# A change to a kernel

A Trainium2 kernel in raw Bass. Each change is traced through the code before it is run; then its result is given, and at the end why.

## The inputs

From the reference program:

~~~python
D_MODEL = 1024
BATCH = 1
SEQ = 1024
DEPTH = 2
N_META = 16
GRID_W = 64
N_MIXERS = 3
RMS_EPS = 1e-6
NA_HEADS = 16
NA_HEAD_DIM = D_MODEL // NA_HEADS
WIN_H = 8
WIN_W = 16
COL_QBLOCK = WIN_W
COL_KBLOCK = 2 * WIN_W
GQA_Q_HEADS = 16
GQA_KV_HEADS = 4
GQA_HEAD_DIM = D_MODEL // GQA_Q_HEADS
Q_BLOCK = 128
ROPE_THETA = 10000.0
ML_HEADS = 4
ML_QK_DIM = D_MODEL // (2 * ML_HEADS)
ML_V_DIM = D_MODEL // ML_HEADS
ML_CHUNK = 64
FFN_RAW = -(-8 * D_MODEL // 3)
FFN_HIDDEN = -(-FFN_RAW // 256) * 256
kernel_name = 'hybrid_natten_gqa_mlstm_encoder'
_drawn_inputs = setup_inputs
def setup_inputs(seed: int = 0) -> dict:
    key = jax.random.key(seed)
    ks = jax.random.split(key, 24)
    f32 = jnp.float32
    n_a = len(range(0, DEPTH, N_MIXERS))
    n_b = len(range(1, DEPTH, N_MIXERS))
    n_c = len(range(2, DEPTH, N_MIXERS))
    def w(k, shape, fan_in):
        return jax.random.normal(k, shape, f32) * (fan_in ** -0.5)
    def gain(k, shape):
        return 1.0 + 0.05 * jax.random.normal(k, shape, f32)
    gqa_cols = (GQA_Q_HEADS + 2 * GQA_KV_HEADS) * GQA_HEAD_DIM
    ml_cols = 2 * ML_HEADS * ML_QK_DIM + 2 * ML_HEADS * ML_V_DIM + 4 * ML_HEADS
    ib = 0.1 * jax.random.normal(ks[15], (n_c, 2, ML_HEADS), f32)
    fb = jnp.linspace(3.0, 6.0, ML_HEADS, dtype=f32) + 0.1 * jax.random.normal(ks[16], (n_c, 2, ML_HEADS), f32)
    c_gate_bias = jnp.stack([ib[:, 0], fb[:, 0], ib[:, 1], fb[:, 1]], axis=1)
    return {
        'x': jax.random.normal(ks[0], (BATCH, SEQ, D_MODEL), f32),
        'meta_tokens': jax.random.normal(ks[1], (N_META, D_MODEL), f32),
        'norm_mix': gain(ks[2], (DEPTH, D_MODEL)),
        'norm_ffn': gain(ks[3], (DEPTH, D_MODEL)),
        'norm_final': gain(ks[4], (D_MODEL,)),
        'a_w_qkv': w(ks[5], (n_a, D_MODEL, 3 * D_MODEL), D_MODEL),
        'a_rel_bias': 0.5 * jax.random.normal(ks[6], (n_a, NA_HEADS, 2 * WIN_H - 1, 2 * WIN_W - 1), f32),
        'a_meta_bias': 0.1 * jax.random.normal(ks[7], (n_a, NA_HEADS, N_META), f32),
        'a_w_o': w(ks[8], (n_a, D_MODEL, D_MODEL), D_MODEL),
        'b_w_qkv': w(ks[9], (n_b, D_MODEL, gqa_cols), D_MODEL),
        'b_q_norm': gain(ks[10], (n_b, GQA_HEAD_DIM)),
        'b_k_norm': gain(ks[11], (n_b, GQA_HEAD_DIM)),
        'b_w_o': w(ks[12], (n_b, D_MODEL, D_MODEL), D_MODEL),
        'c_w_in': w(ks[13], (n_c, D_MODEL, ml_cols), D_MODEL),
        'c_gate_bias': c_gate_bias,
        'c_out_norm': gain(ks[14], (n_c, ML_HEADS * ML_V_DIM)),
        'c_w_o': w(ks[17], (n_c, ML_HEADS * ML_V_DIM, D_MODEL), ML_HEADS * ML_V_DIM),
        'ffn_w1': w(ks[18], (DEPTH, D_MODEL, FFN_HIDDEN), D_MODEL),
        'ffn_w3': w(ks[19], (DEPTH, D_MODEL, FFN_HIDDEN), D_MODEL),
        'ffn_w2': w(ks[20], (DEPTH, FFN_HIDDEN, D_MODEL), FFN_HIDDEN),
    }
def setup_inputs(seed=0):
    import zlib
    import numpy as np
    out = dict(_drawn_inputs(seed))
    spreads = {}
    factors = {'norm_mix': 3.271, 'a_meta_bias': 8.0, 'b_q_norm': 8.0, 'b_k_norm': 8.0}
    for name, (base, spread) in spreads.items():
        noise = np.random.default_rng([zlib.crc32(name.encode()), seed]).standard_normal(out[name].shape)
        drawn = base * np.exp(spread * noise) if base else spread * noise
        out[name] = __import__('jax').numpy.asarray(drawn.astype(out[name].dtype))
    for name, factor in factors.items():
        out[name] = (out[name] * factor).astype(out[name].dtype)
    return out
~~~

## The kernel

This version passes the check below. Parts that the changes do not touch are left out, as marked.

~~~python
from contextlib import ExitStack
import numpy as np
import concourse.bass as bass
from concourse import mybir
from concourse.alu_op_type import AluOpType as ALU
F32 = mybir.dt.float32
F32R = mybir.dt.float32r
BF16 = mybir.dt.bfloat16
ACT = mybir.ActivationFunctionType
AX = mybir.AxisListType
P = 128
D = 1024
KC = D // P
GRID = 1024
META = 16
T = GRID + META
NB = 3
CW = 348
TP = NB * CW
BANKS = [(NB, CW), (2, 512)]
TOK = [TP, GRID]
TW = 9 * P
ROWS, COLS = 16, 64
HR = ROWS // 2
CB = 16
NJ = COLS // CB
# ... lines 27 to 31 left out
SN = (WR + 1) * WC
KN = (ROWS + 2) * COLS
HD = 64
NH = 16
NPAIR = NH // 2
TILES = 18
VF = 5
# ... lines 39 to 45 stand in the diff
FIT = HID // (2 * P)
EPS = 1e-6
NEG = 1e30
NG = 4
GH = NH // NG
QB = 512
NBP = GH * GRID // (2 * QB)
# ... lines 53 to 88 left out
def build(nc, A, C, out):
    es = ExitStack()
    with es:
        def sem(name):
            return es.enter_context(nc.semaphore(name))
# ... lines 94 to 101 left out
        PS = es.enter_context(nc.psum_tensor("PS", [P, 8, 512], F32))
        D0, D1 = 0, 3
# ... lines 104 to 107 left out
        rstd = sb("rstd", [P, TP], F32)
        ssq = sb("ssq", [P, TP], F32)
        ident = sb("ident", [P, P], F32)
        ones = sb("ones", [P, P], F32)
        gains = sb("gains", [P, 5, KC], F32)
        gnb = sb("gnb", [P, 2], F32)
        ssx = sb("ssx", [P, 9], F32)
        ssv = sb("ssv", [P, 9], F32)
        ssy = sb("ssy", [P, 9], F32)
        sst = sb("sst", [P, 9], F32)
# ... lines 118 to 138 left out
        with ExitStack() as st_h:
            h = sb("h", [P, KC, TP], F32, st_h)
            with ExitStack() as st:
                xt = sb("xt", [P, 9, D], F32, st)
                sq_in = sb("sq_in", [P, 2, TP], F32, st)
# ... lines 144 to 271 left out
        s_gt = sem("gains_transposed")
        s_const = sem("gains_ready")
# ... lines 274 to 278 left out
        s_df = sem("group_read")
# ... lines 280 to 282 left out
        s_uh = sem("u_hi_made")
        s_ur = sem("u_ready")
        s_acc = sem("squares_added")
        s_ssq = sem("squares_summed")
        s_st = sem("stat_done")
        s_rt = sem("root_taken")
# ... lines 289 to 299 stand in the diff
        s_gh = sem("g_hi_made")
        s_gr = sem("g_ready")
        s_hsp = sem("h_spilled")
        s_hld = sem("h_loaded")
        s_osp = sem("gqa_o_lo_spilled")
        s_old = sem("o_lo_loaded")
# ... lines 306 to 317 left out
        G_NA, G_GQ = 1, 45
# ... lines 319 to 328 left out
        w_qkv, w_qkv_b = kview(A["a_w_qkv"][0]), kview(A["b_w_qkv"][0])
# ... lines 330 to 334 left out
        x_g = A["x"][0].rearrange("(r c) d -> r c d", c=COLS)
# ... lines 336 to 404 left out
        s_xr = [sem(f"up_raw{i}_loaded") for i in range(RAWS)]
# ... lines 406 to 423 left out
        def _(sp):
            def fetch(n, slot, src):
                if not (isinstance(n, int) and n < 2):
                    sp.wait_ge(s_wrd, n - 1)
                if len(src.shape) == 4:
                    dst = wraw[:, slot, :].rearrange("p (k s c) -> p k s c", s=2, c=HD)
                    sp.dma_start(dst[:, :, 0, :], src[:, :, 0, :]).then_inc(s_rawk[slot], 16)
                    sp.dma_start(dst[:, :, 1, :], src[:, :, 1, :]).then_inc(s_raw[slot], 16)
                    return
                dst = wraw[:, slot, 0:src.shape[1] * P].rearrange("p (k c) -> p k c", c=P)
                sp.dma_start(dst, src).then_inc(s_raw[slot], 16)
            def fetch_chunk(n, w, c0):
                for j in range(2):
                    fetch(n + j, j, w[:, 4 * j:4 * j + 4, bass.ds(c0, P)])
            def fetch_products(l):
                w, ops, us, ul_ = [w_1[l], w_3[l]], OPS[l], U_S[l], U_L[l]
                def block_of(r, need, q, i, e, b, j):
                    sp.wait_ge(s_wrd, need)
                    sp.dma_start(rb[l][r].rearrange("p (k c) -> p k c", c=P),
                                 w[q][:, 4 * j:4 * j + 4, bass.ds(2 * P * i + (2 * P * e + P * b), P)]).then_inc(s_xr[r], 16)
                def down(r, need, i, e, d):
                    sp.wait_ge(s_wrd, need)
# ... lines 446 to 465 left out
                sp.wait_ge(s_wrd, us)
                sp.wait_ge(s_tl, 4 * l + 3)
# ... lines 468 to 484 left out
            def fetch_wo(l, m0=0):
                with sp.Fori(m0, KC) as m:
                    fetch_chunk(2 * m + U_WO[l], w_o[l], P * m)
            def load_bias(p):
                if p < 2:
                    sp.wait_ge(s_brow, 32)
                else:
                    sp.wait_ge(s_bm, 34 * (p - 1))
                for x in range(2):
                    for r in range(HR):
                        a0 = (7 if x else 11) - r
                        sp.dma_start(biasb[CB * r:CB * r + CB, p % 2, :, x, :],
# ... lines 497 to 507 stand in the diff
            fetch_chunk(6, w_qkv, P)
            load_bias(1)
            for p in range(NPAIR - 1):
                fetch_chunk(6 * p + 8, w_qkv, D + P * (p + 1))
                fetch_chunk(6 * p + 10, w_qkv, 2 * D + P * (p + 1))
                if p + 2 < NPAIR:
                    fetch_chunk(6 * p + 12, w_qkv, P * (p + 2))
                    load_bias(p + 2)
            fetch_chunk(U_WO[0], w_o[0], 0)
            sp.wait_ge(s_un, U_WO[0])
            for k in range(KC - 1):
                sp.wait_ge(s_osp0, 32 * (k + 1))
                sp.dma_start(uh[:, k, :].bitcast(F32), oh_spill[:, k, :]).then_inc(s_ox[k // 4], 16)
                sp.dma_start(ul[:, k, :].bitcast(F32), ol_spill[:, k, :]).then_inc(s_ox[k // 4], 16)
            fetch_wo(0, 1)
            fetch_products(0)
            def fetch_item(i):
                g, c = divmod(i, 3)
                if c < 2:
                    fetch_chunk(U_GQ + 2 * i, w_qkv_b, 2 * P * g + P * c)
# ... lines 528 to 530 left out
            def turn(i):
                sp.wait_ge(s_qraw, i + 1)
                if i >= 2:
                    sp.wait_ge(s_ra, i - 1)
                else:
                    sp.wait_ge(s_rs, 3)
# ... lines 537 to 550 left out
            for g in range(NG - 1):
                sp.wait_ge(s_gol, NBP * (g + 1))
                sp.dma_start(ol_spill[:, 2 * g:2 * g + 2, 0:GRID], ob2[:, :, :]).then_inc(s_osp, 16)
            sp.wait_ge(s_osp, 16 * (NG - 1))
            sp.wait_ge(s_gpv, 2 * KT * NBP * (NG - 1))
# ... lines 556 to 558 left out
            sp.wait_ge(s_gpv, 2 * KT * NBP * NG)
            sp.wait_ge(s_dacc, DADD * NBP * NG)
            for m in range(KC):
                sp.dma_start(h[:, m, :], h_spill[:, m, :]).then_inc(s_hld, 16)
            fetch_wo(1, 2)
            fetch_products(1)
            for i in range(8):
                sp.wait_ge(s_fca, i + 1)
                sp.wait_ge(s_fcb, i + 1)
# ... lines 568 to 570 left out
            for stored in s_out:
                sp.wait_ge(stored, 16 * 8 // OUTS)
        @block.gpsimd
        def _(po):
            def split(n, slot, loads, w=512):
                po.wait_ge(s_raw[slot], 16 * loads)
                if not (isinstance(n, int) and n < 2):
                    po.wait_ge(s_un, n - 1)
                nc.gpsimd.tensor_tensor(wh[:, slot, 0:w], wraw[:, slot, 0:w],
                                        ones[:, 0:1].to_broadcast([P, w]), ALU.mult).then_inc(s_whi, 1)
                po.wait_ge(s_whi, 2 * loads - 1 + slot)
                nc.gpsimd.tensor_tensor(wl[:, slot, 0:w], wraw[:, slot, 0:w],
                                        wh[:, slot, 0:w].bitcast(F32), ALU.subtract).then_inc(s_wrd, 1)
            def split_pair(n, half, w=512, kv=None):
                if kv is not None:
                    for k_loaded in s_rawk:
                        po.wait_ge(k_loaded, 16 * (kv + 1))
                split(n, 0, half + 1, w)
                split(n + 1, 1, half + 1, w)
            def split_ffn(l):
# ... lines 591 to 593 left out
                def sum_of(dst, a, b, op_, c):
                    nc.gpsimd.tensor_tensor(rb[l][dst], rb[l][a], rb[l][b], op_).then_inc(s_wsum, 1)
                    po.wait_ge(s_wsum, c)
                def lo(o, c, r):
                    slot = (o + 1) % ring
                    po.wait_ge(s_xhi, c + (x + o))
                    nc.gpsimd.tensor_tensor(wlr[l][slot], rb[l][r], whr[l][slot].bitcast(F32),
                                            ALU.subtract).then_inc(s_wrd, 1)
                def quad(o, last, c, s, r, loads):
# ... lines 603 to 605 left out
                    po.wait_ge(s_xr[r[A21]], loads)
                    if l == 0:
                        lo(o2 + 1, c, r[A21])
                        po.wait_ge(s_wrd, c + (U_S[l] + o2 + 1))
# ... lines 610 to 616 left out
                    po.wait_ge(s_wrd, c + (U_S[l] + o6))
# ... lines 618 to 620 left out
                with po.Fori(0, ITS) as i:
# ... lines 622 to 630 left out
                    lo(op(l, 1, 15 + j), c, DOWN[1][j])
                for j in range(4):
                    lo(op(l, 1, 19 + j), c, TAIL[j])
            def split_wo(l):
                with po.Fori(1, KC) as i:
                    split_pair(2 * i + U_WO[l], i + (U_WO[l] - MADE[l]) // 2)
            def split_unit(n):
# ... lines 638 to 648 stand in the diff
            nc.gpsimd.memset(mbn[:, :, :, :], NEG).then_inc(s_zero, 1)
            split_unit(4)
            split_unit(5)
            for t in (ohb[:, :].bitcast(F32), olb[:, :].bitcast(F32)):
                nc.gpsimd.memset(t, 0.0).then_inc(s_zero, 1)
            def strips(p):
                po.wait_ge(s_df, 3 * p + (G_NA + 3))
                po.wait_ge(s_vtf, VF * p)
                for cls, at_ in ((0, 8), (1, 0)):
                    nc.gpsimd.tensor_tensor(vt[:, 16 + cls, at_:at_ + META], vals[:, GRID:T],
                                            ones[:, 0:META], ALU.mult).then_inc(s_vs, 1)
                for j in range(NJ):
                    dst = vt[:, 4 * j:4 * j + 4, :].rearrange("p a (b c) -> p (a b) c", c=WC)
                    for b in range(NJ):
                        lo, hi = max(K0[j], CB * b), min(K0[j] + WC, CB * b + CB)
                        if lo < hi:
                            src = vals[:, 256 * b:256 * b + 256].rearrange("p (r c) -> p r c", c=CB)
                            nc.gpsimd.tensor_copy(dst[:, :, lo - K0[j]:hi - K0[j]],
                                                  src[:, :, lo - CB * b:hi - CB * b]).then_inc(s_vs, 1)
            def tile_bias(p, v, hd):
                n = TILES * p + 2 * v + hd
                if v == 0:
                    po.wait_ge(s_bload[p % 2], 32 * HR * (p // 2 + 1))
                if n >= 4:
                    po.wait_ge(s_sb, n - 3)
# ... lines 674 to 684 left out
            po.wait_ge(s_mbn, 2)
            po.wait_ge(s_na, 32)
            po.wait_ge(s_ur, KC)
            po.wait_ge(s_hsp, 16 * KC)
# ... lines 689 to 691 left out
            for p in range(NPAIR):
                for v in range(9):
# ... lines 694 to 696 left out
                    if p == 0 and v == 0:
                        split_unit(6)
                        po.wait_ge(s_vt0, 1)
# ... lines 700 to 706 left out
            def zero_odd():
                nc.gpsimd.memset(accp[:, :, :], 0.0).then_inc(s_z1, 1)
                po.wait_ge(s_z1, 1)
# ... lines 710 to 714 left out
                po.wait_ge(s_z1, 7)
                nc.gpsimd.tensor_copy(kx[1][0:64, T:TW], zero[0:64, 0:TW - T]).then_inc(s_z1, 1)
                po.wait_ge(s_z1, 8)
                nc.gpsimd.tensor_copy(ks[1][:, TP:TW], zero[:, 0:TW - TP]).then_inc(s_z1, 1)
                po.wait_ge(s_z1, 9)
                nc.gpsimd.tensor_scalar(kx[1][64:65, 0:GRID], zero[64:65, :], 1.0, None, ALU.add).then_inc(s_z1, 1)
                nc.gpsimd.tensor_scalar(kx[1][64:65, GRID:T], zero[64:65, 0:META], 1.0, None, ALU.add).then_inc(s_z1, 1)
            for i in range(ITEMS):
                split_pair(U_GQ + 2 * i, (U_GQ - MADE[1]) // 2 + i, kv=i // 3 if i % 3 == 2 else None)
            po.wait_ge(s_un, U_GQ + 2 * ITEMS)
# ... lines 725 to 727 left out
            po.wait_ge(s_z1, 11)
            def p_sum(n, kt):
                first = KT * n
                po.wait_ge(s_gex, 2 * (first + kt + 1))
                if kt == 1:
                    if n:
                        po.wait_ge(s_dacc, DADD * (n - 1) + 2)
                    nc.gpsimd.tensor_tensor(accp[:, :, :], pf[:, first % PB, :, :], pf[:, (first + 1) % PB, :, :],
                                            ALU.add).then_inc(s_pacc, 1)
                    return
                po.wait_ge(s_pacc, PADD * n + kt - 1)
                nc.gpsimd.tensor_tensor(accp[:, :, :], accp[:, :, :], pf[:, (first + kt) % PB, :, :],
                                        ALU.add).then_inc(s_pacc, 1)
            def o_lo(n):
                g, bp = divmod(n, NBP)
                c, half = divmod(bp, 2)
                cols = slice(QB * half, QB * half + QB)
                dst = ol[:, 2 * g + c, cols] if g == NG - 1 else ob2[:, c, cols].bitcast(F32R)
                po.wait_ge(s_goh, n + 1)
                nc.gpsimd.tensor_tensor(dst, ob2[:, c, cols], oh[:, 2 * g + c, cols].bitcast(F32),
                                        ALU.subtract).then_inc(s_gol, 1)
            def lo_part(g, part):
                par = g % 2
                po.wait_ge(s_gqh, 5 * g + (part + 1))
# ... lines 752 to 761 left out
            for g in range(NG):
                for s in range(STEPS):
# ... lines 764 to 771 left out
                    if s in L_AT and g + 1 < NG:
                        po.wait_ge(s_pacc, PADD * n + min(kt, PADD))
                        lo_part(g + 1, L_AT.index(s))
                        po.wait_ge(s_gql, 5 * (g + 1) + L_AT.index(s) + 1)
# ... lines 776 to 778 left out
        def _(pe):
            def unit(n, slot, set_, xh, xl, ks_, first, last, l=0, ur=None, done=True, mixed=False):
                nb, cw = BANKS[l]
                pe.wait_ge(s_wrd, n + 1)
                for i, k in enumerate(ks_):
                    w0 = P * (k % 4)
                    a, b = wh[:, slot, w0:w0 + P], wl[:, slot, w0:w0 + P]
                    if ur is not None:
                        pe.wait_ge(s_ur, ur + k + 1)
                    for ti, (w, x) in enumerate(((a, xh), (a, xl), (b, xh))):
                        for c in range(nb):
                            mm = nc.tensor.matmul(
                                PS[:, set_ + c, 0:cw], w, x[k][:, c * cw:(c + 1) * cw],
                                start=(first and i == 0 and ti == 0),
                                stop=(last and i == len(ks_) - 1 and ti == 2), skip_group_check=mixed)
                if done:
                    mm.then_inc(s_un, 1)
            def dense(n, set_, xh, xl, need, l=0):
                pe.wait_ge(s_df, need)
                for j in range(2):
                    unit(n + j, j, set_, xh, xl, range(4 * j, 4 * j + 4), j == 0, j == 1, l)
            def chunks(t):
                return [t[:, k, :] for k in range(KC)]
            uhc, ulc = chunks(uh), chunks(ul)
            def dense_of_new_u(n, k, need, l=0, set_=D0):
                if need:
# ... lines 805 to 814 stand in the diff
                for c in range(nb):
                    mm = nc.tensor.matmul(PS[:, set_ + c, 0:cw], w, x[:, c * cw:(c + 1) * cw],
                                          start=True, stop=True)
                return mm
            def spread_first():
# ... lines 820 to 828 stand in the diff
                pe.wait_ge(s_df, G_ST[k])
                spread(D1, ones[:, :], ssq[:, :], k // 3).then_inc(s_st, 1)
            def ffn(l):
                ub, gb, us, ring = U_FF[l], G_FF[l], U_S[l], RING[l]
                nb, cw = BANKS[l]
                k0, tb, hb, db, mb = ROWS_MADE * l, QUADS * l, 8 * (ITS + 1) * l, 4 * FIT * l, ROWS_MADE * l
                uh_, ul_ = chunks(u_hi[2 * l + 1]), chunks(u_lo[2 * l + 1])
                set1, set3 = ((D0, 5), (5, D1))[l]
                dense_of_new_u(ub, 2 * l + 1, gb - 2, l, set1)
                dense(ub + 2, set3, uh_, ul_, gb, l)
                dense(ub + 4, set1, uh_, ul_, gb + 1, l)
                pe.wait_ge(s_gm, mb + 1)
                dense(ub + 6, set3, uh_, ul_, gb + 1, l)
                def product(o, x, bank, start, stop=True):
                    (xh, xl), a, b = x, whr[l][(o + 1) % ring], wlr[l][(o + 1) % ring]
                    for k in range(4):
                        for ti, (w, y) in enumerate(((a, xh), (a, xl), (b, xh))):
                            mm = nc.tensor.matmul(PS[:, bank, 0:cw], w[:, P * k:P * k + P], y[:, k, :],
                                                  start=(start and k == 0 and ti == 0),
                                                  stop=(stop and k == 3 and ti == 2), skip_group_check=True)
# ... lines 849 to 922 left out
                def tail_sets(m):
                    if m < 2:
                        pe.wait_ge(s_ha, hb + 8 * ITS + 7 + m)
                    else:
                        pe.wait_ge(s_df, gb + 1 + m)
# ... lines 928 to 965 left out
            def proj_out():
                ohc, olc = chunks(oh), chunks(ol)
                n, last = U_WO[1], NBP * NG - 1
                pe.wait_ge(s_df, G_WO[1])
                pe.wait_ge(s_old, 16 * (NG - 1))
                unit(n, 0, D0, ohc, olc, range(0, 4), True, False, 1, mixed=True)
                p_sums(last)
                unit(n + 1, 1, D0, ohc, olc, range(4, 6), False, False, 1, done=False, mixed=True)
                pe.wait_ge(s_gol, last - 1)
                unit(n + 1, 1, D0, ohc, olc, range(6, 7), False, False, 1, done=False, mixed=True)
                a, b = wh[:, 1, 3 * P:4 * P], wl[:, 1, 3 * P:4 * P]
                for half in range(2):
# ... lines 978 to 981 left out
                    for ti, (w, x) in enumerate(((a, ohc[7]), (a, olc[7]), (b, ohc[7]))):
                        mm = nc.tensor.matmul(PS[:, D0 + half, :], w, x[:, QB * half:QB * half + QB],
                                              start=False, stop=(ti == 2), skip_group_check=True)
                mm.then_inc(s_un, 1)
                dense(n + 2, D1, ohc, olc, G_WO[1], 1)
                with pe.Fori(1, KC // 2) as i:
# ... lines 988 to 1008 stand in the diff
                    pe.wait_ge(s_df, need)
                if i == 0:
                    pe.wait_ge(s_wrd, n + slot + 1)
                a, b = wh[:, slot, P * i:P * i + P], wl[:, slot, P * i:P * i + P]
                for ti, (w, x) in enumerate(((a, uhc), (a, ulc), (b, uhc))):
                    for bk in range(NB):
                        mm = nc.tensor.matmul(PS[:, D0 + bk, 0:CW], w, x[c][:, bk * CW:(bk + 1) * CW],
                                              start=(c == 0 and ti == 0), stop=(c == 7 and ti == 2),
                                              skip_group_check=True)
# ... lines 1018 to 1025 left out
            def scores(p, v):
                n = TILES * p + 2 * v
                if v == 0:
                    pe.wait_ge(s_df, G_NA + 3 * p + 1)
# ... lines 1030 to 1073 left out
            def pv(p, j):
# ... lines 1075 to 1079 left out
                if j == 4:
                    for hd in range(2):
                        r = slice(64 * hd, 64 * hd + 64)
# ... lines 1083 to 1085 left out
                o0 = 256 * (j % 2)
                parts = [(4 * j + 1, 1, 0, 256), (4 * j + 2, 2, 0, 256), (4 * j, 0, 0, 128),
                         (4 * j + 3, 3, 128, 256), (16 + j % 2, 3, 0, 128), (16 + j % 2, 0, 128, 256)]
                for i, (tile, idx, a, b) in enumerate(parts):
                    for hd in range(2):
                        r = slice(64 * hd, 64 * hd + 64)
                        mm = nc.tensor.matmul(PS[r, 5, o0 + a:o0 + b], vx[:, tile, r],
# ... lines 1093 to 1101 stand in the diff
                    def fill():
                        k = next(done)
                        if p < NPAIR - 1:
                            filler(6 * (p + 1) + k // 8 * 2, k % 8, G_NA + 3 * (p + 1) + k // 8)
                        elif k in O_FILL:
                            o_filler(O_FILL.index(k))
                    if p == 0 and v == 0:
                        pe.wait_ge(s_df, G_NA + 1)
                        unit(4, 0, D0, uhc, ulc, range(0, 4), True, False, mixed=True)
                    scores(p, v)
                    if p == 0 and v == 0:
                        unit(5, 1, D0, uhc, ulc, range(4, 8), False, True, mixed=True)
                    if v:
                        probs(p, v - 1, VF * p + min(max(2 * v - 2, 0) * 2, VF))
                    elif p:
# ... lines 1117 to 1138 left out
            def head_sums(i, bank):
# ... lines 1140 to 1142 left out
                for j in range(3 if c == 2 else 2):
                    mm = nc.tensor.matmul(PS[32 * j:32 * j + 32, bank, 0:NT[j]], selb[:, c, :],
                                          sqb[:, i % 2, QB * j:QB * j + NT[j]], start=True, stop=True,
                                          skip_group_check=True)
                mm.then_inc(s_ga, 1)
            def head_rstd(g, c, j, out_):
                k = slice(32 * j, 32 * j + 32)
                return nc.tensor.matmul(out_, bcb[k, c, :], r_gq[k, 0:NT[j]], start=True, stop=True,
                                        skip_group_check=True)
# ... lines 1152 to 1161 left out
            def qkv_item(i):
                g, c = divmod(i, 3)
                set_ = D1 if i % 2 else D0
                if i == 1:
                    pe.wait_ge(s_df, G_GQ)
                else:
                    pe.wait_ge(s_qsq, i - 1)
                for part in range(4):
                    unit(U_GQ + 2 * i + part // 2, part // 2, set_, uhc, ulc, range(2 * part, 2 * part + 2),
                         part == 0, part == 3, 0 if c == 2 else 1, done=part % 2 == 1, mixed=True)
                    if part == 1:
                        if i > 1:
                            pe.wait_ge(s_va, taken(i - 2))
                        done = 3 * max(g - 1, 0) if c < 2 else 3 * g - 1
                        if g and done:
                            pe.wait_ge(s_mt, done)
# ... lines 1178 to 1250 left out
            def p_v(s):
# ... lines 1252 to 1258 left out
                for e in range(2):
                    nc.tensor.matmul(PS[64 * e:64 * e + 64, OB[n % 2], :], vg[par][:, kt, :],
                                     pf[:, s % PB, e, :], start=(kt == 0), stop=(kt == KT - 1),
                                     skip_group_check=True).then_inc(s_gpv, 1)
# ... lines 1263 to 1320 left out
            pe.wait_ge(s_df, G_FF[1] + 10)
# ... lines 1322 to 1338 left out
        def _(act):
            def squares(k, m, buf, sem_, need):
# ... lines 1341 to 1344 left out
                nc.scalar.activation(buf[:, m % 2, 0:t], h[:, m, 0:t], ACT.Square).then_inc(s_sq, 1)
                if k == 4:
                    nc.scalar.activation(hg[:, m, :], h[:, m, 0:GRID], ACT.Copy,
                                         scale=gains[:, 4, m:m + 1]).then_inc(s_hg, 1)
                if k < 4:
                    if k == 2 and m >= 6:
                        act.wait_ge(s_un, U_GQ)
                    nc.scalar.activation(u_hi[k][:, m, 0:t], h[:, m, 0:t], ACT.Copy,
                                         scale=gains[:, k, m:m + 1]).then_inc(s_uh, 1)
            def root(k):
                act.wait_ge(s_df, G_ST[k] + 1)
                t = TOK[k // 3]
                nc.scalar.activation(ssq[:, 0:t], rstd[:, 0:t], ACT.Sqrt).then_inc(s_rt, 1)
            def ffn(l):
# ... lines 1359 to 1408 left out
                for k in range(KC):
                    for e in range(2):
                        dst = ((b11_, b12_), (b21_, b22_))[k // 4][e]
                        nc.scalar.activation(dst[:, k % 4, :], h[:, k, cw * e:cw * e + cw], ACT.Copy,
                                             scale=gains[:, 2 * l + 1, k:k + 1]).then_inc(s_hgt, 1)
                act.wait_ge(s_df, gb + 1)
# ... lines 1415 to 1418 left out
                act.wait_ge(s_df, gb + 2)
# ... lines 1420 to 1489 left out
                for m in range(KC):
                    squares(2 * l + 2, m, sq_ffn[l], s_df, gb + 3 + m)
# ... lines 1492 to 1495 left out
            def proj_out(l):
# ... lines 1497 to 1499 left out
                for m in range(KC):
                    squares(2 * l + 1, m, sq_wo[l], s_df, G_WO[l] + m + 1)
                root(2 * l + 1)
            for i, gain in enumerate((A["norm_mix"][0], A["norm_ffn"][0], A["norm_mix"][1], A["norm_ffn"][1],
                                      A["norm_final"])):
                act.dma_start(graw[KC * i:KC * i + KC, :], gain.rearrange("(k p) -> k p", p=P)).then_inc(s_graw, 16)
# ... lines 1506 to 1530 stand in the diff
                          ).then_inc(s_brow, 16)
            act.dma_start(shifted[:, NH * ARR * EW:NH * ARR * EW + 1], ident[0:CB, P - 1:P],
# ... lines 1533 to 1539 stand in the diff
            for e in range(2):
                act.dma_start(gnb[64 * e:64 * e + 64, 0:1], A["b_q_norm"].rearrange("a (d b) -> (a d) b", b=1)).then_inc(s_gc2, 16)
            act.dma_start(gnb[0:64, 1:2], A["b_k_norm"].rearrange("a (d b) -> (a d) b", b=1)).then_inc(s_gc2, 16)
            act.wait_ge(s_zero, 5)
            def key_order(p):
                act.wait_ge(s_df, 3 * p + (G_NA + 2))
                if p >= 2:
                    act.wait_ge(s_s, TILES * (p - 1))
                kp = keys[:, p % 2, :]
                grid = kp[:, COLS:COLS + GRID].rearrange("p (r j c) -> p r j c", j=NJ, c=CB)
                nc.scalar.activation(grid, ssq[:, 0:GRID].rearrange("p (j r c) -> p r j c", j=NJ, c=CB),
                                     ACT.Copy).then_inc(s_kn, 1)
                for row in (0, ROWS + 1):
                    for c0 in (8, 32):
                        nc.scalar.activation(kp[:, COLS * row + c0:COLS * row + c0 + META],
                                             ssq[:, GRID:T], ACT.Copy).then_inc(s_kn, 1)
            def exp(p, v, hd):
# ... lines 1557 to 1559 left out
                nc.scalar.activation(pb[:, n % 4, 0:w], pb[:, n % 4, 0:w], ACT.Exp,
                                     bias=small[:, n % 4, 0:1], scale=-1.0,
                                     accum_out=small[:, n % 4, 1:2]).then_inc(s_ex, 1)
# ... lines 1563 to 1628 left out
            def take_raw(i):
# ... lines 1630 to 1639 left out
                nc.scalar.activation(banks(sqb[:, i % 2, 0:n], l), PS[:, set_:set_ + nb, 0:cw],
                                     ACT.Square).then_inc(s_qsq, 1)
# ... lines 1642 to 1652 left out
            def hi_part(g, par, n):
# ... lines 1654 to 1656 left out
                elif n == 1:
                    nc.scalar.activation(kx[par][0:64, 0:T], kvc[0:64, g, 0:T], ACT.Copy).then_inc(s_gs1, 1)
# ... lines 1659 to 1675 left out
            def o_hi(n, a, w):
                g, bp = divmod(n, NBP)
                c, half = divmod(bp, 2)
                cols = slice(QB * half + a, QB * half + a + w)
# ... lines 1680 to 1742 left out
            nc.scalar.activation(sst[:, 8:9], ones[:, 0:1], ACT.Sqrt).then_inc(s_rt, 1)
            act.wait_ge(s_fv, 1)
            nc.scalar.activation(ssy[:, 0:8], ssv[:, 0:8], ACT.Sqrt).then_inc(s_rt, 1)
            act.wait_ge(s_rs, 5)
            for i in range(8):
# ... lines 1748 to 1750 left out
                nc.scalar.activation(fin[:, i % OUTS, 0:512], PS[:, F_BANK[i % 4][0], :], ACT.Copy,
                                     scale=ssv[:, i:i + 1]).then_inc(s_fca, 1)
        @block.vector
        def _(dve):
# ... lines 1755 to 1768 left out
            def refine(v, y, t, n):
# ... lines 1770 to 1775 left out
                nc.vector.tensor_scalar(t, t, 1.5, None, ALU.add).then_inc(s_nw, 1)
                dve.wait_ge(s_nw, 4 * n + 4)
                return nc.vector.tensor_tensor(v, y, t, ALU.mult)
            def rsqrt(k, buf):
# ... lines 1780 to 1782 left out
                nc.vector.tensor_scalar(banks(rstd[:, 0:TOK[l]], l), PS[:, D1:D1 + nb, 0:cw], 1.0 / D, EPS,
                                        ALU.mult, ALU.add).then_inc(s_df, 1)
                if k == 2:
                    dve.wait_ge(s_df, G_GQ)
                    for j in range(3):
                        rows = slice(32 * j, 32 * j + 32)
# ... lines 1789 to 1791 left out
                refine(rstd[:, 0:TOK[l]], ssq[:, 0:TOK[l]], buf[:, 0, 0:TOK[l]], k).then_inc(s_rs, 1)
                dve.wait_ge(s_rs, k + 1)
            def add_to_h(m, set_, need_sem, need, l):
# ... lines 1795 to 1797 left out
                nc.vector.tensor_tensor(hm, PS[:, set_:set_ + nb, 0:cw], hm, ALU.add).then_inc(s_df, 1)
            def ffn(l):
# ... lines 1800 to 1806 left out
                def tt(out_, x, y, op_, sem_):
                    nc.vector.tensor_tensor(out_, x, y, op_).then_inc(sem_, 1)
# ... lines 1809 to 1875 left out
                def down(m, set_, sem_, need, done):
# ... lines 1877 to 1931 left out
                for m in range(KC):
                    down(m, at_[m % 2], *unit_sem(n, op(l, 1, 19), 4 * i + 4, m), s_df)
# ... lines 1934 to 1938 left out
            def proj_out(l):
                dve.wait_ge(s_hld, 16 * KC * (l + 1))
                for m in range(KC):
                    add_to_h(m, D1 if m % 2 else D0, s_un, U_WO[l] + 2 * m + 2, l)
                    if m:
                        add_square(2 * l + 1, m - 1, sq_wo[l])
                add_square(2 * l + 1, KC - 1, sq_wo[l])
# ... lines 1946 to 1991 stand in the diff
                dve.wait_ge(s_un, 6 * p + 2)
                if p >= 2:
                    dve.wait_ge(s_s, TILES * (p - 1))
                nc.vector.scalar_tensor_tensor(banks(q2[:, p % 2, 0:TP]), PS[:, D0:D0 + NB, 0:CW], -HD ** -0.5,
                                               banks(rstd[:, :]), op0=ALU.mult, op1=ALU.mult).then_inc(s_df, 1)
            def take_k(p):
                dve.wait_ge(s_un, 6 * p + 4)
                dve.wait_ge(s_kn, 5 * p)
                set_ = D0 if p else D1
                nc.vector.tensor_tensor(banks(ssq[:, :]), PS[:, set_:set_ + NB, 0:CW], banks(rstd[:, :]),
                                        ALU.mult).then_inc(s_df, 1)
            def take_v(p):
                dve.wait_ge(s_un, 6 * p + 6)
                dve.wait_ge(s_vs, 12 * p)
                nc.vector.tensor_tensor(banks(vals[:, :]), PS[:, D0:D0 + NB, 0:CW], banks(rstd[:, :]),
                                        ALU.mult).then_inc(s_df, 1)
# ... lines 2008 to 2090 left out
            nc.vector.tensor_copy(kx[0][0:64, T:TW], y_gq[0:64, 0:TW - T]).then_inc(s_z0, 1)
            nc.vector.tensor_copy(ks[0][:, TP:TW], y_gq[:, 0:TW - TP]).then_inc(s_z0, 1)
            dve.wait_ge(s_z0, 14)
            for a, n in ((0, QB), (QB, QB), (GRID, META)):
                nc.vector.tensor_scalar(kx[0][64:65, a:a + n], y_gq[64:65, 0:n], 1.0, None, ALU.add).then_inc(s_z0, 1)
            dve.wait_ge(s_vx, 4)
            def take_sums(i, bank):
# ... lines 2098 to 2101 left out
                nc.vector.scalar_tensor_tensor(v_gq[0:64, :], PS[0:64, bank, :], 1.0 / HD,
                                               epsx[0:64, :] if c == 0 else v_gq[0:64, :], op0=ALU.mult,
                                               op1=ALU.add).then_inc(s_va, 1)
                if c == 2:
                    nc.vector.scalar_tensor_tensor(v_gq[64:96, 0:NT[2]], PS[64:96, bank, 0:NT[2]], 1.0 / HD,
                                                   epsx[64:96, 0:NT[2]], op0=ALU.mult,
                                                   op1=ALU.add).then_inc(s_va, 1)
            def head_rsqrt(g, step):
# ... lines 2110 to 2121 left out
                elif step == 3:
                    nc.vector.tensor_scalar(v, v, 1.5, None, ALU.add).then_inc(s_cn, 1)
# ... lines 2124 to 2126 left out
            def rope(i):
# ... lines 2128 to 2137 left out
                nc.vector.tensor_tensor(a, a, b, ALU.add).then_inc(s_ra, 1)
            def scale_v(g):
                dve.wait_ge(s_qraw, 3 * g + 3)
                nc.vector.tensor_tensor(kvc[64:P, g, :], kvc[64:P, g, :], rstd[64:P, :], ALU.mult).then_inc(s_vf, 1)
# ... lines 2142 to 2193 left out
            nc.vector.tensor_copy(ident_r[:, :], ident[:, :]).then_inc(s_idr, 1)
# ... lines 2195 to 2200 left out
            def sum_last_full(n):
# ... lines 2202 to 2205 left out
                nc.vector.tensor_tensor(accd[:, :, :], pf[:, (first + KT - 3) % PB, :, :],
                                        pf[:, (first + KT - 2) % PB, :, :], ALU.add).then_inc(s_dacc, 1)
            def sum_rest(n):
                dve.wait_ge(s_dacc, DADD * n + 1)
                dve.wait_ge(s_pacc, PADD * (n + 1))
                nc.vector.tensor_tensor(accd[:, :, :], accd[:, :, :], accp[:, :, :], ALU.add).then_inc(s_dacc, 1)
                dve.wait_ge(s_dacc, DADD * n + 2)
                dve.wait_ge(s_gex, 2 * KT * (n + 1))
                nc.vector.tensor_tensor(accd[0:META, :, :], accd[0:META, :, :],
                                        pf[0:META, (KT * n + KT - 1) % PB, :, :], ALU.add).then_inc(s_dacc, 1)
            def o_part(n, part):
                g, bp = divmod(n, NBP)
                c, half = divmod(bp, 2)
                cols = slice(part * QB // 2, part * QB // 2 + QB // 2)
                a = QB * half + cols.start
                dve.wait_ge(s_sum, 2 * (n + 1))
                nc.vector.reciprocal(rcp[:, cols], PS[:, 4, cols]).then_inc(s_grcp, 1)
# ... lines 2223 to 2253 left out
            for part in range(2):
                cols = slice(QB + part * QB // 2, QB + (part + 1) * QB // 2)
# ... lines 2256 to 2327 left out
~~~

## The check

Each version is built for the chip and then run in the instruction-level simulator with its race detector on. The run must end, and the outputs must be finite and agree with the reference within bounds. A version can fail by a data race, a semaphore race, a deadlock, NaN or inf, wrong values, a read of memory that it has not written, or a refusal by the build. The simulator fills memory that was never written with NaN and refuses most reads of bytes that still belong to an earlier tile.

## Change 1, to the kernel above

~~~diff
--- before.py
+++ after.py
@@ -39,7 +39,6 @@
 FILL_AT = [3, 3, 2] * 3
 O_FILL = [14, 15, 16, 17, 19, 20, 22]
 PV_AT = [2, 5, 7, 8]
-X_BANK = [6, 4]
 OUTS = 4
 F_BANK = [(6, 7), (5, 2), (0, 1), (3, 4)]
 HID = 2816
@@ -289,11 +288,13 @@
         s_rs = sem("rstd_ready")
         s_nw = sem("refinement_step")
         s_vt = sem("gqa_v_transposed")
-        s_xl = [sem(f"x_tile{i}_loaded") for i in range(9)]
+        s_xl = [sem(f"x_left_half{i}_loaded") for i in range(9)]
+        s_xl2 = [sem(f"x_right_half_pair{i}_loaded") for i in range(4)]
         s_xt = sem("x_transposed")
         s_xra = sem("x_bank6_read")
         s_pad = sem("pad_zeroed")
         s_xsq = sem("x_tile_squared")
+        s_xadd = sem("x_squares_added")
         s_rv = sem("token_mean_made")
         s_rb = sem("first_rstd_banks_read")
         s_silu = sem("silu_made")
@@ -497,11 +498,15 @@
                                      bias_rows[:, 2 * p:2 * p + 2, a0:a0 + WR, :]
                                      .rearrange("c h a e -> c h (a e)")).then_inc(s_bload[p % 2], 16)
             sp.dma_start(ident[:, :], C["ident"]).then_inc(s_id, 16)
-            for i in range(8):
-                sp.dma_start(xt[:, i, :],
-                             x_g[:, HR * i:HR * i + HR, :]).then_inc(s_xl[i], 16)
-            sp.dma_start(xt[0:META, 8, :], A["meta_tokens"]).then_inc(s_xl[8], 16)
-            fetch_chunk(0, w_qkv, 0)
+            for f in range(2):
+                cols = slice(512 * f, 512 * f + 512)
+                for i in range(8):
+                    sp.dma_start(xt[:, i, cols], x_g[:, HR * i:HR * i + HR, cols]
+                                 ).then_inc(s_xl2[i // 2] if f else s_xl[i], 16)
+                    if i == 5:
+                        fetch(f, f, w_qkv[:, 4 * f:4 * f + 4, 0:P])
+                if f == 0:
+                    sp.dma_start(xt[0:META, 8, :], A["meta_tokens"]).then_inc(s_xl[8], 16)
             fetch_chunk(2, w_qkv, D)
             fetch_chunk(4, w_qkv, 2 * D)
             load_bias(0)
@@ -638,11 +643,11 @@
                 split(n, n % 2, n // 2 + 1)
             nc.gpsimd.memset(bias_table, 0.0).then_inc(s_zero, 1)
             nc.gpsimd.memset(vt[:, :, :], 0.0).then_inc(s_vt0, 1)
-            po.wait_ge(s_pad, 3)
+            po.wait_ge(s_pad, 4)
             for n in range(4):
                 split_unit(n)
-            po.wait_ge(s_xt, 9)
-            po.wait_ge(s_xsq, 9)
+            po.wait_ge(s_xt, 18)
+            po.wait_ge(s_xsq, 18)
             po.wait_ge(s_gt, 1)
             for t in (keys[:, :, :], q2[:, :, TP:TW], pb[:, :, :]):
                 nc.gpsimd.memset(t, 0.0).then_inc(s_zero, 1)
@@ -805,10 +810,7 @@
                     pe.wait_ge(s_df, need)
                 xh, xl = chunks(u_hi[k]), chunks(u_lo[k])
                 unit(n, 0, set_, xh, xl, range(0, 4), True, False, l, KC * k)
-                if k:
-                    stat(k)
-                else:
-                    spread_first()
+                stat(k)
                 unit(n + 1, 1, set_, xh, xl, range(4, 8), False, True, l, KC * k)
             def spread(set_, w, x, l=0):
                 nb, cw = BANKS[l]
@@ -820,9 +822,9 @@
                 pe.wait_ge(s_rs, 1)
                 for i in range(9):
                     n = P if i < 8 else TP - GRID
-                    mm = nc.tensor.matmul(PS[:, D1 + i // 4, P * (i % 4):P * (i % 4) + n],
-                                          ssv[:, i:i + 1].to_broadcast([P, P]), ident[:, 0:n],
-                                          start=True, stop=True)
+                    out_ = PS[:, 6 + i // 4, P * (i % 4):P * (i % 4) + n] if i < 8 else PS[:, D0 + 2, CW:CW + n]
+                    mm = nc.tensor.matmul(out_, ssv[:, i:i + 1].to_broadcast([P, P]), ident[:, 0:n],
+                                          start=True, stop=True, skip_group_check=True)
                 mm.then_inc(s_st, 1)
             def stat(k):
                 pe.wait_ge(s_ssq, k)
@@ -988,21 +990,26 @@
                     for b, set_ in ((0, D0), (1, D1)):
                         dense(4 * i + (n + 2 * b), set_, ohc, olc, 2 * i + (G_WO[1] + b - 1), 1)
             pe.wait_ge(s_id, 16)
+            def turn_x(f, i):
+                n, s = P if i < 8 else META, 9 * f + i
+                if f == 0:
+                    pe.wait_ge(s_xl[i], 16)
+                elif i < 8:
+                    pe.wait_ge(s_xl2[i // 2], 32)
+                if s >= 4:
+                    pe.wait_ge(s_xra, s - 3)
+                for k in range(4):
+                    mm = nc.tensor.transpose(PS[:, 4 + s % 4, k * n:(k + 1) * n],
+                                             xt[0:n, i, 512 * f + k * P:512 * f + (k + 1) * P], ident[0:n, 0:n])
+                mm.then_inc(s_xt, 1)
             for i in range(9):
-                n = P if i < 8 else META
-                pe.wait_ge(s_xl[i], 16)
-                if i >= 2:
-                    pe.wait_ge(s_xra, i - 1)
-                for k in range(KC):
-                    mm = nc.tensor.transpose(PS[:, X_BANK[i % 2] + k // 4, k % 4 * n:(k % 4 + 1) * n],
-                                             xt[0:n, i, k * P:(k + 1) * P], ident[0:n, 0:n])
-                mm.then_inc(s_xt, 1)
+                turn_x(0, i)
                 if i == 5:
                     pe.wait_ge(s_graw, 80)
                     nc.tensor.transpose(PS[:, 0, 0:5 * KC], graw[:, :], ident[0:5 * KC, 0:5 * KC]).then_inc(s_gt, 1)
             pe.wait_ge(s_const, 1)
             pe.wait_ge(s_xra, 9)
-            pe.wait_ge(s_pad, 3)
+            pe.wait_ge(s_pad, 4)
             def filler(n, c, need):
                 slot, i = divmod(c, 4)
                 if c == 0:
@@ -1093,9 +1100,16 @@
                                               pt[:, j % 2, hd, idx, a:b], start=(i == 0), stop=(i == 5),
                                               skip_group_check=True)
                 mm.then_inc(s_pv, 1)
-            dense_of_new_u(0, 0, 0)
-            pe.wait_ge(s_rb, 2)
-            dense(2, D1, uhc, ulc, G_NA)
+            for f in range(2):
+                for k in range(4):
+                    if f == 0:
+                        for i in ((0, 1), (2, 3), (4, 5), (6, 7, 8))[k]:
+                            turn_x(1, i)
+                    unit(f, f, D0, uhc, ulc, range(4 * f + k, 4 * f + k + 1), f == 0 and k == 0, f == 1 and k == 3,
+                         0, 0, done=k == 3, mixed=True)
+            unit(2, 0, D1, uhc, ulc, range(0, 4), True, False, mixed=True)
+            spread_first()
+            unit(3, 1, D1, uhc, ulc, range(4, 8), False, True, mixed=True)
             for p in range(NPAIR):
                 for v in range(9):
                     done = iter(range(sum(FILL_AT[:v]), 24))
@@ -1506,25 +1520,35 @@
             act.wait_ge(s_zero, 1)
             act.dma_start(bias_table.rearrange("h (a e) -> h a e", e=EW)[:, 4:19, 1:32], A["a_rel_bias"][0],
                           allow_slow_non_contiguous=True).then_inc(s_bfill, 16)
-            act.wait_ge(s_pad, 3)
-            for i in range(9):
-                n = P if i < 8 else META
-                if i >= 2:
-                    act.wait_ge(s_xsq, i - 1)
-                act.wait_ge(s_xl[i], 16)
-                nc.scalar.activation(sq_in[0:n, i % 2, 0:D], xt[0:n, i, :], ACT.Square,
-                                     accum_out=ssx[0:n, i:i + 1]).then_inc(s_xsq, 1)
-            act.wait_ge(s_const, 1)
-            act.wait_ge(s_xra, 9)
+            act.wait_ge(s_pad, 4)
+            def x_squares(f, i):
+                n, s = P if i < 8 else META, 9 * f + i
+                if s >= 2:
+                    act.wait_ge(s_xsq, s - 1)
+                if f == 0:
+                    act.wait_ge(s_xl[i], 16)
+                elif i < 8:
+                    act.wait_ge(s_xl2[i // 2], 32)
+                nc.scalar.activation(sq_in[0:n, s % 2, 0:512], xt[0:n, i, 512 * f:512 * f + 512], ACT.Square,
+                                     accum_out=(sst if f else ssx)[0:n, i:i + 1]).then_inc(s_xsq, 1)
             def first_hi(m):
                 nc.scalar.activation(uh[:, m, :], h[:, m, :], ACT.Copy,
                                      scale=gains[:, 0, m:m + 1]).then_inc(s_uh, 1)
+            for i in range(9):
+                x_squares(0, i)
+            act.wait_ge(s_const, 1)
+            act.wait_ge(s_xra, 9)
             for m in range(4):
                 first_hi(m)
+            for i in range(4):
+                x_squares(1, i)
+            act.wait_ge(s_xra, 18)
+            for m in range(4, KC):
+                first_hi(m)
+            for i in range(4, 9):
+                x_squares(1, i)
             act.wait_ge(s_rv, 1)
             nc.scalar.activation(ssy[:, :], ssv[:, :], ACT.Sqrt).then_inc(s_rt, 1)
-            for m in range(4, KC):
-                first_hi(m)
             act.wait_ge(s_bfill, 16)
             act.dma_start(shifted[:, 0:NH * ARR * EW].rearrange("c (h n) -> h c n", h=NH),
                           bias_table.rearrange("h (b n) -> h b n", b=1).to_broadcast([NH, CB, ARR * EW])
@@ -1533,7 +1557,7 @@
                           allow_slow_non_contiguous=True).then_inc(s_brow, 16)
             for m in range(KC):
                 act.dma_start(h_spill[:, m, :], h[:, m, :]).then_inc(s_hsp, 16)
-            act.wait_ge(s_xsq, 9)
+            act.wait_ge(s_xsq, 18)
             act.dma_start(maskb[:, :, :, :], C["mask"]).then_inc(s_na, 16)
             act.dma_start(mb_raw[:, :], A["a_meta_bias"].rearrange("a h m -> a (h m)")
                           .partition_broadcast(P)).then_inc(s_na, 16)
@@ -1946,46 +1970,55 @@
                 rsqrt(2 * l + 1, sq_wo[l])
             nc.vector.memset(ones[:, :], 1.0).then_inc(s_pad, 1)
             nc.vector.memset(h[:, :, T:TP], 0.0).then_inc(s_pad, 1)
-            nc.vector.memset(ssx[:, :], 1.0).then_inc(s_pad, 1)
-            for i in range(9):
-                dve.wait_ge(s_xt, i + 1)
-                if i == 6:
-                    dve.wait_ge(s_gt, 1)
-                    nc.vector.tensor_copy(gains[:, :, :].rearrange("p g k -> p (g k)"),
-                                          PS[:, 0, 0:5 * KC]).then_inc(s_const, 1)
-                if i < 8:
-                    j, z = divmod(i, 2)
-                    nc.vector.tensor_copy(h[:, :, 2 * P * j:2 * P * j + 2 * P]
-                                          .rearrange("p k (r c) -> p k r c", c=CB)[:, :, :, HR * z:HR * z + HR],
-                                          PS[:, X_BANK[i % 2]:X_BANK[i % 2] + 2, :]
-                                          .rearrange("p b (k r c) -> p (b k) r c", c=HR, r=ROWS)).then_inc(s_xra, 1)
-                    continue
-                nc.vector.tensor_copy(h[:, :, GRID:T].rearrange("p (b k) n -> p b k n", b=2),
-                                      PS[:, X_BANK[i % 2]:X_BANK[i % 2] + 2, 0:4 * META]
-                                      .rearrange("p b (k n) -> p b k n", n=META)).then_inc(s_xra, 1)
-            dve.wait_ge(s_xsq, 9)
-            nc.vector.tensor_scalar(ssv[:, :], ssx[:, :], 1.0 / D, EPS, ALU.mult, ALU.add).then_inc(s_rv, 1)
-            dve.wait_ge(s_const, 1)
-            dve.wait_ge(s_pad, 3)
-            dve.wait_ge(s_xra, 9)
+            for t in (ssx, sst):
+                nc.vector.memset(t[:, :], 1.0).then_inc(s_pad, 1)
+            def take_x(f, i):
+                s = 9 * f + i
+                dve.wait_ge(s_xt, s + 1)
+                rows, bank = h[:, 4 * f:4 * f + 4, :], PS[:, 4 + s % 4, :]
+                if i == 8:
+                    nc.vector.tensor_copy(rows[:, :, GRID:T], bank[:, 0:4 * META].rearrange("p (k n) -> p k n", n=META)
+                                          ).then_inc(s_xra, 1)
+                    return
+                j, z = divmod(i, 2)
+                nc.vector.tensor_copy(rows[:, :, 2 * P * j:2 * P * j + 2 * P]
+                                      .rearrange("p k (r c) -> p k r c", c=CB)[:, :, :, HR * z:HR * z + HR],
+                                      bank.rearrange("p (k r c) -> p k r c", c=HR, r=ROWS)).then_inc(s_xra, 1)
             def first_lo(m):
                 dve.wait_ge(s_uh, m + 1)
                 nc.vector.scalar_tensor_tensor(ul[:, m, :], h[:, m, :], gains[:, 0, m:m + 1],
                                                uh[:, m, :].bitcast(F32), op0=ALU.mult,
                                                op1=ALU.subtract).then_inc(s_ur, 1)
+            for i in range(9):
+                if i == 6:
+                    dve.wait_ge(s_gt, 1)
+                    nc.vector.tensor_copy(gains[:, :, :].rearrange("p g k -> p (g k)"),
+                                          PS[:, 0, 0:5 * KC]).then_inc(s_const, 1)
+                take_x(0, i)
+            dve.wait_ge(s_const, 1)
+            dve.wait_ge(s_pad, 4)
+            take_x(1, 0)
+            dve.wait_ge(s_xra, 9)
             for m in range(4):
                 first_lo(m)
+                for i in ((1, 2), (3, 4), (5, 6), (7, 8))[m]:
+                    take_x(1, i)
+            dve.wait_ge(s_xra, 18)
+            for m in range(4, KC):
+                first_lo(m)
+            dve.wait_ge(s_xsq, 18)
+            nc.vector.tensor_tensor(ssx[:, :], ssx[:, :], sst[:, :], ALU.add).then_inc(s_xadd, 1)
+            dve.wait_ge(s_xadd, 1)
+            nc.vector.tensor_scalar(ssv[:, :], ssx[:, :], 1.0 / D, EPS, ALU.mult, ALU.add).then_inc(s_rv, 1)
             dve.wait_ge(s_rt, 1)
             refine(ssv[:, :], ssy[:, :], sst[:, :], 0).then_inc(s_rs, 1)
-            for m in range(4, KC):
-                first_lo(m)
             dve.wait_ge(s_st, 1)
             for z in range(2):
                 nc.vector.tensor_copy(rstd[:, 0:GRID].rearrange("p (j r c) -> p j r c", r=ROWS, c=CB)
                                       [:, :, :, HR * z:HR * z + HR],
-                                      PS[:, D1:D1 + 2, :].rearrange("p b (i z r c) -> p z (b i) r c", z=2, r=ROWS, c=HR)
+                                      PS[:, 6:8, :].rearrange("p b (i z r c) -> p z (b i) r c", z=2, r=ROWS, c=HR)
                                       [:, z]).then_inc(s_rb, 1)
-            nc.vector.tensor_copy(rstd[:, GRID:TP], PS[:, D1 + 2, 0:TP - GRID]).then_inc(s_df, 1)
+            nc.vector.tensor_copy(rstd[:, GRID:TP], PS[:, D0 + 2, CW:CW + TP - GRID]).then_inc(s_df, 1)
             dve.wait_ge(s_rb, 2)
             dve.wait_ge(s_df, 1)
             def take_q(p):
~~~

### Trace

1. Hunks in order.
   - `X_BANK` is deleted.
   - `s_xl` is renamed; `s_xl2` (4) and `s_xadd` (1) are new.
   - SP loads x as 512-column halves and interleaves the two first weight fetches.
   - Pool waits become `s_pad` 4, `s_xt` 18, `s_xsq` 18.
   - `dense_of_new_u` always calls `stat(k)`.
   - `spread_first` moves to banks 6, 7 and bank 2 columns 348 to 367.
   - PE's `turn_x(f, i)` uses bank `4 + s % 4`; second-half transposes are interleaved with units 0 and 1, and the spread goes between units 2 and 3.
   - ACT squares halves into `ssx` and `sst`.
   - DVE gets `take_x`, a sum of `ssx` and `sst`, and new bank reads.

2. Loads. For f=0, tile i goes to `xt[:, i, 0:512]` with `s_xl[i]` 16. For f=1 it goes to columns 512 to 1023, two tiles per `s_xl2[i // 2]`. Could `wait_ge(s_xl2[i // 2], 32)` pass early with two DMAs on one semaphore? The Trainium skill's DMA page warns that intermediate counts do not say which bytes landed. Only two DMAs ever increment each such semaphore, so 32 is the full total and needs both. Meta is loaded whole in f=0; f=1, i=8 has no wait, but PE and ACT each waited on `s_xl[8]` in their own f=0 pass. The source is [16, 8, 512] into [128, 512]: the row-major order is (r, c) against partition, and element counts match.

3. Weight fetches. `fetch(f, f, w_qkv[:, 4*f:4*f+4, 0:P])` has n of 0 and 1, so no wait on `s_wrd`; slot, source and the `s_raw` increment equal those of `fetch_chunk(0, w_qkv, 0)`. The next fetch, n=2, waits `s_wrd` 1, which Pool gives after `s_pad` 4 and `s_raw[0]` 16. All x loads are already queued by then.

4. `s_pad`. DVE increments for `ones`, the `h` pad, `ssx` and `sst`: 4. Every printed waiter asks for 4.

5. Transpose banks. s = 9f+i. s=0..3 use 4, 5, 6, 7 with no wait. s=4 waits `s_xra` 1, given by the read of s=0 from bank 4. s=9 uses bank 5 and waits 6, the read of s=5. s=17 uses bank 5 and waits 14, the read of s=13. DVE takes run in s order (0,0)..(0,8),(1,0)..(1,8), so the count names the right read. Four transposes of 128 columns fill exactly 512 fp32. The gains transpose uses bank 0, and PE waits `s_const` before unit 0 writes there.

6. Can the interleave deadlock? DVE performs `take_x(1, 0)` before `first_lo(0)`; PE issues turns (1,0) and (1,1) before unit 0's k=0.
   - k=0 waits `s_ur` 1: `first_lo(0)` needs `s_uh` 1, which ACT gives after `s_const` and `s_xra` 9.
   - DVE then takes (1,1), (1,2). Turn (1,2) follows k=0, already released.
   - k=1 needs `s_ur` 2: after take (1,2), available. Turns (1,4), (1,5) wait `s_xra` 10 and 11.
   - k=2 needs `s_ur` 3: after takes (1,3), (1,4), whose turns precede it. Turns (1,6) to (1,8) wait 12, 13, 14; 14 is the take of (1,4), before `first_lo(2)`.
   - k=3 needs `s_ur` 4: after takes (1,5), (1,6), turned already.
   - ACT needs `s_xra` 18 before `first_hi(4)`; DVE reaches it after `first_lo(3)`, which needs only `s_uh` 4.
   
   Unit 1's k=4 waits `s_ur` 5 and `s_wrd` 2. No cycle closes.

7. The rest of the start-up chain. Pool's `split_unit(2)` waits `s_un` 1, from unit 0 with `done=k == 3`; `split_unit(3)` waits 2. PE then runs unit 2 and waits `s_rs` 1. DVE waits `s_xsq` 18 after `first_lo(7)`; ACT's last five squares come after `first_hi(7)` and wait only on loads and `s_xsq`. Then `s_rv`, `s_rt`, `s_rs`. This ends.

8. Accumulation flags of units 0 and 1. `start` holds only for f=0, k=0, ti=0, in each of banks 0 to 2; `stop` at f=1, k=3. Column `w0 = P * (k % 4)` and `x[k]` take k=0..7 correctly; positional `0, 0` are `l` and `ur`. Transposes in between touch banks 4 to 7 only, so they cannot clear the group's bits.

9. Does unit 2 overwrite banks 4 and 5 while DVE still reads s=16 and 17? Its own wait is only `s_wrd`. PE passed `s_ur` 8 in unit 1, and DVE issues `first_lo(4)` only after `dve.wait_ge(s_xra, 18)`. The same order covers the spread in banks 6 and 7.

10. The spread's last piece lands in bank 2 at 348 to 367, within 512, beside unit 0/1's finished sums. The PSUM page of the Trainium skill says a first matmul clears bits over the bank but not data. No later matmul adds to those sums before `take_q(0)` reads them. Could PE write bank 2 while DVE reads it? `take_q(0)` follows the `rstd` copies, after `s_st` 1. Unit 4's next write there waits `s_df` 2, given by `take_q(0)`. The D1 group open between units 2 and 3 is in banks 3 to 5, untouched by the spread.

11. The removed `pe.wait_ge(s_rb, 2)` guarded D1, where the spread used to be. Bank 6/7 reads are complete before `take_q(0)` by `dve.wait_ge(s_rb, 2)`, and PE waits `s_df` 2 before unit 4 and `scores`. That suffices.

12. Sums. ACT writes `ssx[0:n, i]` for f=0 and `sst[0:n, i]` for f=1. Does `accum_out` add to the memset 1.0? `small[:, n % 4, 1:2]` is reused for every softmax as an accumulator output with no printed clearing, which fits overwriting. Rows 16 to 19 of column 8 become 1+1=2: finite, and `h` is zero in that padding. `refine` later uses `sst` as scratch, after `dve.wait_ge(s_xadd, 1)`, so the add has read it. `sq_in` slots alternate by s with `s_xsq` s-1, sound across the f boundary.

13. Layouts. `bank` columns are k·128 + r·8 + c, matching `"p (k r c)"` with r=16, c=8, and rows `4*f:4*f+4` match transposed columns 512f+128k. The `rstd` copy from banks 6:8 keeps its earlier factorization. One PSUM tensor input per VectorE instruction is kept.

14. Early writes to `uh` and `ul`. `first_hi(0..3)` and `first_lo(0..3)` now run while the right halves of `xt` are still wanted, whereas the old code had finished all of `xt` first. Do they share bytes? The allocation lines are left out. The printed memsets and loads that follow `s_xt` 18 and `s_xsq` 18 concern `keys`, `q2`, `pb` and `maskb`; nothing printed places `uh` over `xt`. This stays a residual risk, as does the total of semaphores with five more.

15. Later users of the `xt` space. Pool waits 18 on both counters. ACT's `maskb` load waits `s_xsq` 18 and follows `s_xra` 18, hence all transposes. `load_bias(0)` follows `s_brow` 32, queued after those same waits.

16. Weighing. No printed line yields a fault. The riskiest new access is unit 2's write of banks 4 and 5 after the last transposes, closed by `dve.wait_ge(s_xra, 18)` ahead of `first_lo(4)` and PE's `s_ur` 8. The unseen placement of `uh` is the main doubt. The forecast is that the version passes.

Verdict before the run: it passes the check (chance of passing: 86 in 100).

### Result

The version passed the check.

## Why change 1 passed

A near version failed with a semaphore race:

~~~text
SemaphoreRace: SP (I-63) increments semaphore 124:x_tile0_loaded from 16 to 32 and is not ordered after PE (I-2815)'s wait for it >= 16, which can be met by SP (I-53) (incremented it to 16) and also by this update: on hardware the wait may pass after either.
~~~

From that version to this one:

~~~diff
--- before.py
+++ after.py
@@ -289,5 +289,6 @@
         s_nw = sem("refinement_step")
         s_vt = sem("gqa_v_transposed")
-        s_xl = [sem(f"x_tile{i}_loaded") for i in range(9)]
+        s_xl = [sem(f"x_left_half{i}_loaded") for i in range(9)]
+        s_xl2 = [sem(f"x_right_half_pair{i}_loaded") for i in range(4)]
         s_xt = sem("x_transposed")
         s_xra = sem("x_bank6_read")
@@ -501,8 +502,10 @@
                 cols = slice(512 * f, 512 * f + 512)
                 for i in range(8):
-                    sp.dma_start(xt[:, i, cols], x_g[:, HR * i:HR * i + HR, cols]).then_inc(s_xl[i], 16)
+                    sp.dma_start(xt[:, i, cols], x_g[:, HR * i:HR * i + HR, cols]
+                                 ).then_inc(s_xl2[i // 2] if f else s_xl[i], 16)
                     if i == 5:
                         fetch(f, f, w_qkv[:, 4 * f:4 * f + 4, 0:P])
-                sp.dma_start(xt[0:META, 8, cols], A["meta_tokens"][:, cols]).then_inc(s_xl[8], 16)
+                if f == 0:
+                    sp.dma_start(xt[0:META, 8, :], A["meta_tokens"]).then_inc(s_xl[8], 16)
             fetch_chunk(2, w_qkv, D)
             fetch_chunk(4, w_qkv, 2 * D)
@@ -990,5 +993,8 @@
             def turn_x(f, i):
                 n, s = P if i < 8 else META, 9 * f + i
-                pe.wait_ge(s_xl[i], 16 * (f + 1))
+                if f == 0:
+                    pe.wait_ge(s_xl[i], 16)
+                elif i < 8:
+                    pe.wait_ge(s_xl2[i // 2], 32)
                 if s >= 4:
                     pe.wait_ge(s_xra, s - 3)
@@ -1520,5 +1526,8 @@
                 if s >= 2:
                     act.wait_ge(s_xsq, s - 1)
-                act.wait_ge(s_xl[i], 16 * (f + 1))
+                if f == 0:
+                    act.wait_ge(s_xl[i], 16)
+                elif i < 8:
+                    act.wait_ge(s_xl2[i // 2], 32)
                 nc.scalar.activation(sq_in[0:n, s % 2, 0:512], xt[0:n, i, 512 * f:512 * f + 512], ACT.Square,
                                      accum_out=(sst if f else ssx)[0:n, i:i + 1]).then_inc(s_xsq, 1)
~~~

The place most easily broken is the completion count for the two halves of each x tile. A waiter on the left half needs 16, while a second load of the same tile is already queued on SP with nothing ordering it after that wait or after the first load's increment.

The near version put both halves on `s_xl[i]`, with waits of `16 * (f + 1)`. Its message names this: SP (I-63) raises `x_tile0_loaded` from 16 to 32 and is not ordered after PE (I-2815)'s wait for 16, which SP (I-53) or I-63 can meet. The rule is the message's. The Trainium skill's DMA page gives the chip's reason: two DMAs in flight on one semaphore can fill a count together before either has fully landed.

Here the line `.then_inc(s_xl2[i // 2] if f else s_xl[i], 16)` gives each left half its own semaphore. A right-half pair does share one, but its waiters ask for `wait_ge(s_xl2[i // 2], 32)`, the full total of two increments of 16, so no partial count releases them. The meta tile is loaded once, whole, under `if f == 0`, and PE and ACT each wait `s_xl[8]` in their f=0 pass before reading its right half.

The trace in hindsight. The forecast was right. Step 2 decided it: it asked whether the shared `s_xl2` count could be met early and closed that with the full total of 32. It also covered the meta tile, which has no f=1 wait.

Three steps are wrong in a detail, none of which changes the forecast. Step 1 says the second-half transposes are interleaved with units 0 and 1, but `if f == 0:` keeps them all in unit 0. Step 15 says the `s_brow` loads are queued after the same waits as the `maskb` load, but ACT queues them before `act.wait_ge(s_xsq, 18)`; the order still holds, because `act.wait_ge(s_rv, 1)` precedes them and DVE makes `s_rv` only after `dve.wait_ge(s_xsq, 18)`. Step 14 says the allocation lines are left out, but that of `xt` is printed, and its list of later writes omits the printed `mbn`, `ohb`, `olb` and `mb_raw`.

Step 14 rested on the left-out allocation lines for `uh` and `ul`, and step 12 guessed from printed use that `accum_out` overwrites. The pass settles, for the simulator, the `uh` placement and the semaphore total. The `ssx` and `sst` sums alone would not prove the accumulator's overwrite, since an extra 1.0 in each could stay within bounds.

To carry over. When one load is split into two DMAs, check that no wait for a partial count sits on a semaphore that the later, unordered DMA also raises; sharing is sound here only because every waiter asks for the full total.
